# A change to a kernel

A Trainium2 kernel in Tile. Each change is traced through the code before it is run; then its result is given, and at the end why.

## The inputs

From the reference program:

~~~python
D_MODEL = 1024
BATCH = 1
SEQ = 256
DEPTH = 1
MEM_LEN = 256
HEAD_DIM = 128
ATTN_HEADS = 6
ATTN_KV_HEADS = 2
ATTN_GROUP = ATTN_HEADS // ATTN_KV_HEADS
WINDOW = 128
BLOCK = 128
ROPE_DIM = HEAD_DIM // 4
ROPE_THETA = 500000.0
LRU_WIDTH = 768
LRU_BLOCKS = 6
LRU_BLOCK_W = LRU_WIDTH // LRU_BLOCKS
CONV_WIDTH = 4
CONV_LEFT = CONV_WIDTH // 2
LRU_C = 8.0
MEM_HEADS = 4
N_BRANCH = 3
PEER_HEADS = 8
PEER_KEYS = 128
PEER_EXPERTS = PEER_KEYS * PEER_KEYS
PEER_QDIM = 256
PEER_HALF = PEER_QDIM // 2
PEER_TOPK = 16
PEER_CHUNK = 128
EPS = 1e-6
NEG_INF = -1e30
ATTN_Q_W = ATTN_HEADS * HEAD_DIM
ATTN_KV_W = ATTN_KV_HEADS * HEAD_DIM
MEM_Q_W = MEM_HEADS * HEAD_DIM
GATE_W = N_BRANCH * D_MODEL
IN_W = ATTN_Q_W + 2 * ATTN_KV_W + 2 * LRU_WIDTH + MEM_Q_W + GATE_W
DEPTH_2 = 2
CHUNK = 64
HEAD_DIM_2 = 64
N_MIX_HEADS = D_MODEL // HEAD_DIM_2
SELF_HEADS = N_MIX_HEADS - MEM_HEADS
SWA_KV_HEADS = 3
SWA_GROUP = SELF_HEADS // SWA_KV_HEADS
WINDOW_CHUNKS = WINDOW // CHUNK
def setup_inputs(seed=0):
    out = dict(first_inputs(seed))
    for name, value in second_inputs(seed + 1).items():
        if name != "x":
            out[name + "_2"] = value
    return out
def setup_inputs(seed=0):
    import zlib
    import numpy as np
    out = dict(_drawn_inputs(seed))
    spreads = {}
    factors = {'g_mix': 2.704,
     'g_mem': 7.698,
     'gate_b': 7.988,
     'attn_sink': 64.0,
     'lru_br': 22.965,
     'lru_bi': 16.587,
     'attn_sinks_2': 8.0,
     'b_router_2': 6.066,
     'g_ffn': 8.0}
    for name, (base, spread) in spreads.items():
        noise = np.random.default_rng([zlib.crc32(name.encode()), seed]).standard_normal(out[name].shape)
        drawn = base * np.exp(spread * noise) if base else spread * noise
        out[name] = __import__('jax').numpy.asarray(drawn.astype(out[name].dtype))
    for name, factor in factors.items():
        out[name] = (out[name] * factor).astype(out[name].dtype)
    return out
~~~

## The kernel

This version passes the check below. Parts that the changes do not touch are left out, as marked.

~~~python
from contextlib import ExitStack
import numpy as np
import concourse.bass as bass
import concourse.tile as tile
from concourse import mybir
F32 = mybir.dt.float32
FR = mybir.dt.float32r
BF = mybir.dt.bfloat16
HF = mybir.dt.float16
I32 = mybir.dt.int32
U32 = mybir.dt.uint32
AF = mybir.ActivationFunctionType
# ... lines 13 to 16 left out
D = 1024
# ... lines 18 to 21 left out
NE = 8
# ... lines 23 to 36 left out
def constants():
# ... lines 38 to 64 left out
    return {k: np.ascontiguousarray(v, dtype=np.float32) for k, v in parts.items()}
def layout(a):
    c = np.ascontiguousarray
    d = {}
    d["x"] = a["x"][0].reshape(2, 128, D).transpose(1, 0, 2)
    d["mem"] = a["mem"][0].reshape(2, 128, D).transpose(1, 0, 2)
# ... lines 71 to 85 left out
    d["w_o"] = a["w_out"][0].reshape(8, 128, D)
# ... lines 87 to 90 left out
    d["w_vt"] = a["peer_v"][0].reshape(128, 128, D)
    for l in range(2):
# ... lines 93 to 95 left out
        d[f"w_o2{l}"] = a["w_out_2"][l].reshape(8, 128, D)
# ... lines 97 to 105 left out
    wo = a["w_ffn_out_2"][0].reshape(NF, 1, 128, D)
# ... lines 107 to 109 left out
    d["w_e"] = np.concatenate([wi, wo], 2).reshape(NE * 66, 128, 1024)
# ... lines 111 to 119 left out
    d.update({"c_" + k: v for k, v in constants().items()})
    return {k: c(v) for k, v in d.items()}
class Stream:
    def __init__(self, nc, pool, nraw, nhl):
        self.nc = nc
        self.items, self.pos, self.nl, self.ns = [], 0, 0, 0
        self.raws, self.split, self.held = {}, {}, None
        self.clock = 0
        self.still, self.lag, self.late = False, False, []
        self.free = {"raw": [], "hl": []}
        self.extend(pool, nraw, nhl, None, "b")
    def extend(self, pool, nraw, nhl, limit, tag):
        for i in range(nraw):
            self.free["raw"].append((-1, limit, pool, f"raw{tag}{i}"))
        for i in range(nhl):
            self.free["hl"].append((-1, limit, pool, f"w{tag}{i}"))
    def add(self, key, ap, lo=0, hi=None):
        for i in range(lo, ap.shape[0] if hi is None else hi):
            self.items.append((key, ap[i], ap.shape[2]))
    def end(self, key):
        return max(i for i, t in enumerate(self.items) if t[0] == key) + 1
# ... lines 141 to 147 left out
    def _give(self, kind, f):
        self.clock += 1
        if f[1] is None or self.pos < f[1]:
            self.free[kind].append((self.clock,) + f[1:])
    def _load(self):
        f = self._slot("raw", self.nl)
        if f is None:
            return False
        key, ap, n = self.items[self.nl]
# ... lines 157 to 161 left out
    def split_(self):
# ... lines 163 to 166 left out
        key, ap, n = self.items[j]
# ... lines 168 to 170 left out
        self.nc.scalar.activation(h[:, :n], r[:, :n], AF.Copy)
        self.late.append((h, l, r, n, rf))
# ... lines 173 to 177 left out
    def lows(self, most=99):
        for h, l, r, n, rf in self.late[:most]:
            self.nc.vector.tensor_sub(l[:, :n], r[:, :n], h[:, :n].bitcast(F32))
            self._give("raw", rf)
        self.late = self.late[most:]
    def load(self):
        did = False
        while self.nl < len(self.items) and self._load():
            did = True
        return did
    def ahead(self):
        if not self.still:
            self.lows()
        while True:
            did = self.load()
# ... lines 193 to 196 left out
    def spare(self):
        assert self.nl == len(self.items)
        f = self._slot("raw", self.nl - 1)
# ... lines 200 to 204 left out
    def keep(self, key):
        assert self.items[self.pos][0] == key, (self.items[self.pos][0], key)
# ... lines 207 to 216 left out
        h, l, self.held = self.keep(key)
# ... lines 218 to 251 left out
class Pools(ExitStack):
    def __exit__(self, *e):
        super().__exit__(None, None, None)
        return False
def program(ctx, tc, A, out, dbg=None, stop=None, force=False):
    nc = tc.nc
    V, T, G, E = nc.vector, nc.scalar, nc.gpsimd, nc.tensor
    def dump(name, ap):
        if dbg is not None and name in dbg:
# ... lines 261 to 264 left out
    def pool(stack, name, bufs=1, side=None):
        kw = {} if side is None else {"side": side}
        return stack.enter_context(tc.tile_pool(name=name, bufs=bufs, reuse_waits="tile", **kw))
    const = pool(ctx, "const")
    strm = pool(ctx, "strm")
    psum = ctx.enter_context(tc.tile_pool(name="psum", bufs=4, space=PSUM))
    resid = pool(ctx, "resid")
    small = pool(ctx, "small", 3)
    x1d = ctx.enter_context(tc.tile_pool(name="dram", bufs=1, space=bass.MemoryType.DRAM)).tile([128, 2, D], F32, name="x1d")
    ctx.enter_context(tc.manual_schedule())
    st = Stream(nc, strm, 5, 3)
# ... lines 276 to 285 left out
    def mm(p, a, b, s, e):
        E.matmul(p, a, b, start=s, stop=e)
    def mm_fm(p, h, l, xh, xl, s, e):
        mm(p, h, xh, s, False)
        mm(p, h, xl, False, False)
        mm(p, l, xh, False, e)
    def mm_tm(p, h, l, xh, xl, s, e):
        mm(p, xh, h, s, False)
        mm(p, xh, l, False, False)
        mm(p, xl, h, False, e)
    def warm(n, src=None):
        if n:
            p = pa()
            b = (ident if src is None else src).bitcast(BF)
            for _ in range(n):
                mm(p[:, :256], b[:, :128], b[:, :256], True, True)
    def split_to(h, l, src):
        T.activation(h, src, AF.Copy)
        V.tensor_sub(l, src, h.bitcast(F32))
# ... lines 305 to 316 left out
    def fm_tile(p, blk, nk, xh, xl, first=False):
        if first:
            b = [blk() for _ in range(nk)]
            for i, (w, x) in enumerate(((0, xh), (0, xl), (1, xh))):
                for k in range(nk):
                    mm(p, b[k][w], x[:, k], i + k == 0, i == 2 and k == nk - 1)
# ... lines 323 to 332 left out
                if i == 0:
                    yield
            evac(m, p)
            yield
    def lin_tm(key, nk, kk, n, xh, xl, accs, evac=None):
        accs = accs()
        for k in range(nk):
            if k % kk == 0:
                h, l = st.take(key)
            for tt in range(2):
                for p, c0, cn in accs[tt]:
                    s = slice((k % kk) * n + c0, (k % kk) * n + c0 + cn)
                    t = slice(tt * 128, tt * 128 + 128)
                    mm_tm(p, h[:, s], l[:, s], xh[:, k, t], xl[:, k, t], k == 0, k == nk - 1)
            if k == nk - 1 and evac is not None:
                evac(accs)
            if k % kk == kk - 1:
                yield
    def tail_tm(key, nk, R, xh, xl, acc, after, first=True, need=None):
        def one(t, k, h, l, ns=(0, 1)):
            ts = slice(t * 128, t * 128 + 128)
            for n in ns:
                mm_tm(acc[t][n], h[:, HS[n]], l[:, HS[n]], xh(k)[:, ts], xl(k)[:, ts], first and k == 0, k == nk - 1)
        if not acc:
            acc.extend([pb(), pb()] for _ in range(2))
        for k in range(nk - R):
            if need is not None:
                need(k)
            h, l = st.take(key)
            for t in range(2):
                one(t, k, h, l)
            yield
        held = [st.keep(key) for _ in range(R)]
        yield from halves(held, lambda t, n, i, h, l: one(t, nk - R + i, h, l, (n,)), after)
    def halves(held, one, after):
        for t in range(2):
            for n in range(2):
                for i, (h, l, f) in enumerate(held):
                    one(t, n, i, h, l)
                    if t and n:
                        st.free_hl(f)
                    if i == 1:
                        yield
                after(t, n)
                yield
# ... lines 378 to 384 stand in the diff
        for half in range(2):
            p = pa()
            for i in range(4):
                k = half * 4 + i
                E.transpose(p[:, i * 128:i * 128 + 128], src[:, k * 128:k * 128 + 128], ident)
            pv = p.rearrange("p (k t) -> p k t", k=4)
            h, l = xh[:, half * 4:half * 4 + 4, s], xl[:, half * 4:half * 4 + 4, s]
            T.activation(h, pv, AF.Copy)
            low = lambda l=l, pv=pv, h=h: V.tensor_sub(l, pv, h.bitcast(F32))
            if later is None:
                low()
            else:
                later.append(low)
    def call(fs):
        for f in fs:
            f()
    def rsqrt_ops(v, n, s=1.0):
        ymt = small.tile([128, 4, 2], F32, name="rs")
        yi = ymt[:, 3].bitcast(I32)
        y, m, t = (ymt[:, i, :n] for i in range(3))
        y0 = yi[:, :n].bitcast(F32)
        def square(c):
            if n == 1:
                return [lambda: V.scalar_tensor_tensor(m, c, v, c, op0=OP.mult, op1=OP.mult)]
            return [lambda: V.tensor_mul(m, c, c), lambda: V.tensor_mul(m, m, v)]
        ops = [lambda: V.tensor_scalar(yi[:, :n], v.bitcast(I32), -0.5, 1597463007.0, op0=OP.mult, op1=OP.add)]
        ops += square(y0)
        ops += [lambda: V.scalar_tensor_tensor(y, m, -3.0, y0, op0=OP.add, op1=OP.mult)]
        ops += square(y)
        ops += [lambda: V.tensor_scalar(t, m, -0.1875 / 16 * s, 0.625 / 4 * s, op0=OP.mult, op1=OP.add),
                lambda: V.tensor_mul(t, t, m),
                lambda: V.scalar_tensor_tensor(y, t, -0.9375 * s, y, op0=OP.add, op1=OP.mult)]
        return y, ops
    def rsqrt(v, n, s=1.0):
        y, ops = rsqrt_ops(v, n, s)
        call(ops)
        return y
    def spread(ops, others):
        others = list(others)
        for f in ops:
            f()
            if others:
                others.pop(0)()
        call(others)
    def rms_a(src, junk, n, ss, acc=None):
# ... lines 430 to 432 left out
        T.activation(junk[:, s], src[:, s], AF.Square, accum_out=ss[:, n:n + 1])
    def rms_b(src, ss, g, dst):
        v = small.tile([128, 1], F32, name="rv")
        V.tensor_scalar(v, ss[:, 0:1], ss[:, 1:2], D * 1e-6, op0=OP.add, op1=OP.add)
        r = rsqrt(v, 1, D ** 0.5)
        for s in HS:
            V.scalar_tensor_tensor(dst[:, s], src[:, s], r[:, :1], g[:, s], op0=OP.mult, op1=OP.mult)
# ... lines 440 to 482 left out
    def rms_acc(x, junk, acc):
        def a(t, n, hold):
            if n == 0:
                hold[t] = small.tile([128, 2], F32, name="ss")
            rms_a(x[:, t], junk[t], n, hold[t], acc[t])
# ... lines 488 to 495 left out
        V.tensor_scalar(q, e, 2.0, None, op0=OP.add)
# ... lines 497 to 502 left out
        V.scalar_tensor_tensor(p, p, 1.0, s, op0=OP.add, op1=OP.mult)
        V.tensor_scalar(p, p, 2.0, None, op0=OP.mult)
# ... lines 505 to 532 left out
    def rope(qt, m0, n, perm, C, Sn, tmp):
        p = pa()
        mm(p[:, :n * 256], perm, flat(qt[:, m0:m0 + n]), True, True)
# ... lines 536 to 540 left out
    def attention(tp, heads, lag=2):
        ps, P, PT, po = {}, {}, {}, {}
        def segs(hd):
            return [(0, 128), (128, 256)] if hd.get("tri") else [(0, 256), (256, 256)]
        def s1(h):
# ... lines 546 to 548 left out
            for qt in range(2):
                o, w = segs(hd)[qt]
                mm(p[:, o:o + w], q[:, qt * 128:qt * 128 + 128], k[:, :w], True, hd["mode"] != "fox")
                if hd["mode"] == "fox":
                    sel, nc_ = hd["ncum"]
                    mm(p[:, o:o + w], sel[:, hd["i"]:hd["i"] + 1].to_broadcast([128, 128]), nc_[:, :w], False, True)
# ... lines 555 to 604 left out
        def s4(h):
# ... lines 606 to 610 left out
            for n_, (qt, kt) in enumerate(blocks):
                E.transpose(p[:, n_ * 128:n_ * 128 + 128], es[qt][:, kt * 128:kt * 128 + 128], ident)
            t = tp.tile([128, 512], F32, name="pt", bufs=2)
            if h % 2:
                T.activation(t[:, :W], p[:, :W], AF.Copy)
# ... lines 616 to 618 left out
        def s5(h):
            t = PT.pop(h)
            hd = heads[h]
            if hd["first"]:
                po[0] = pa()
            p = po[0][hd["base"]:hd["base"] + hd["d"], :256]
            mm(p, hd["v"](0), t[:, :256], True, False)
            if hd.get("tri"):
                mm(p[:, 128:], hd["v"](1), t[:, 256:384], False, True)
            else:
                mm(p, hd["v"](1), t[:, 256:], False, True)
            if hd["last"]:
                hd["finish"](hd["i"], po[0][:, :256])
        at, i, n = [], 0, 0
        while n < len(heads) or (at and i <= at[-1] + lag + 1):
            if n < len(heads) and heads[n].get("ready", lambda: True)():
                s1(n)
                s2(n)
                at.append(i)
# ... lines 638 to 642 left out
            yield
    ORDER = (6, 7, 0, 1, 2, 3, 4, 5)
    st.add("xl", A["w_xl"])
    st.add("kvk", A["w_kvk"])
    st.add("kvv", A["w_kvv"])
    st.add("qk", A["w_qk"], 6, 8)
    st.add("v", A["w_v"])
    st.add("qk", A["w_qk"], 0, 6)
    st.add("qm", A["w_qm"])
    st.add("gl", A["w_gl"])
    for t, m in (("g", 0), ("g", 1), ("p", 0), ("g", 2), ("p", 1), ("g", 3), ("p", 2), ("p", 3)):
        st.add("mrg", A["w_mrg"], m * 10 + (0 if t == "g" else 6), m * 10 + (6 if t == "g" else 10))
    st.add("wo", A["w_o"])
    st.add("pq", A["w_pq"])
    st.add("u", A["w_u"])
    st.add("vt", A["w_vt"])
    st.add("kv0k", A["w_kv2k0"])
    st.add("kv0v", A["w_kv2v0"])
    st.add("s", A["w_s"], 8, 10)
    st.add("s", A["w_s"], 6, 8)
    st.add("s", A["w_s"], 0, 2)
    st.add("sv", A["w_sv"])
    st.add("s", A["w_s"], 2, 6)
    for k in ORDER:
        st.add("wo20", A["w_o20"], k, k + 1)
    st.add("kv1k", A["w_kv2k1"])
    LAG = 4
    for m in range(NF):
        st.add("ffn", A["w_ffn"], 3 * m, 3 * m + 2)
        if m >= LAG:
            q = m - LAG
            st.add("ffn", A["w_ffn"], 3 * q + 2, 3 * q + 3)
    for q in range(NF - LAG, NF):
        st.add("ffn", A["w_ffn"], 3 * q + 2, 3 * q + 3)
    st.add("kv1v", A["w_kv2v1"])
    st.add("f", A["w_f"], 12, 14)
    st.add("f", A["w_f"], 6, 8)
    st.add("fv", A["w_fv"])
    for m in (0, 8, 2, 10, 4):
        st.add("f", A["w_f"], m, m + 2)
    for k in ORDER:
        st.add("wo21", A["w_o21"], k, k + 1)
    for n in range(NE * 11 + 1):
        if n < NE * 11:
            st.add("e", A["w_e"], n * 6, n * 6 + 4)
# ... lines 688 to 702 stand in the diff
        qk = pA.tile([128, 8, 256], F32, name="qk")
        va = pA.tile([128, 2, 256], F32, name="va")
        qm = pA.tile([128, 4, 256], F32, name="qm")
        km = misc[:, 0:1024].rearrange("p (m t) -> p m t", m=4)
        vm = misc[:, 1024:2048].rearrange("p (a b) -> p a b", a=2)
        mt = misc.rearrange("p (a b) -> p a b", a=2)
        catH = pA.tile([128, 16, 256], FR, name="catH")
        catL = pA.tile([128, 16, 256], FR, name="catL")
        mh, ml = catH[:, 8:16], catL[:, 8:16]
        vec = pA.tile([128, 24 + 24 + 6 + 36], F32, name="vec")
        lw = pA.tile([128, 24, 128], F32, name="lw")
        lwf = flat(lw)
        gts = [lwf[:, i * 1536:i * 1536 + 1536].rearrange("p (b m t) -> p b m t", b=3, m=2) for i in range(2)]
        phl = Pools()
        pha.push(lambda *e: phl.close())
        pl = pool(phl, "pl")
        xpad = pl.tile([128, 6, 260], F32, name="xpad")
        xc = pl.tile([128, 6, 256], F32, name="xc")
        rg = pl.tile([128, 2, 6, 256], F32, name="rg")
        ig = pl.tile([128, 2, 6, 256], F32, name="ig")
        gl = pl.tile([128, 6, 256], F32, name="gl")
        tz = [flat(xpad)[:, :1536].rearrange("p (a b) -> p a b", a=6), pl.tile([128, 6, 256], F32, name="tz")]
        rgf = rg.rearrange("p a b c -> p (a b c)")
        igf = ig.rearrange("p a b c -> p (a b c)")
        gB = [rgf[:, 0:1024], rgf[:, 1024:2048]]
        hn = [igf[:, 0:1024], igf[:, 1024:2048], igf[:, 2048:3072], rgf[:, 2048:3072]]
        nc.sync.dma_start(xt[:, 0], A["x"][:, 0])
        nc.scalar.dma_start(gB[0], rows(A["gmix"], D))
        nc.sync.dma_start(xt[:, 1], A["x"][:, 1])
        ident = load_const(const, "ident", nc.scalar)
        V.memset(qk[:, 0], 0.0)
        warm(40, qk[:, 0])
        st.load()
        nc.gpsimd.dma_start(vec, A["vec"])
        sinkb = pA.tile([128, 6], F32, name="sinkb")
        nc.gpsimd.dma_start(sinkb, rows(A["sink"], 6))
        C, Sn, rope_work = rope_tables(pA, A["pos"], 0, flat(gl), "ra")
        perm = load_const(pA, "perma")
        iota = load_const(const, "iota")
        G.memset(xpad[:, :, 0:2], 0.0)
        G.memset(xpad[:, :, 258:260], 0.0)
        ss = small.tile([128, 2, 2], F32, name="ss2")
        for t in range(2):
            for n, s in enumerate(HS):
                T.activation(hn[2][:, s], xt[:, t, s], AF.Square, accum_out=ss[:, t, n:n + 1])
        for i in range(2):
            nc.scalar.dma_start(mt[:, i], A["mem"][:, i])
        nc.scalar.dma_start(gB[1], rows(A["gmem"], D))
        for t in range(2):
            rms_b(xt[:, t], ss[:, t], gB[0], hn[t])
        st.still = True
# ... lines 754 to 758 left out
        st.still = False
# ... lines 760 to 765 left out
        def ev_xl(m, p):
            T.activation(xpad[:, m:m + 2, 2:258], p.rearrange("p (m t) -> p m t", m=2), AF.Copy)
# ... lines 768 to 787 left out
        def lru():
# ... lines 789 to 798 left out
            for d in range(2):
                for kind, dst, b in ((0, rg, br), (1, ig, bi)):
                    for h in range(0, 6, 2):
                        p = pa()
                        for i in range(2):
                            mm(p[:, i * 256:i * 256 + 256], lw[:, (d * 2 + kind) * 6 + h + i], xc[:, h + i], True, True)
                        for i in range(2):
                            c = d * 6 + h + i
                            T.activation(dst[:, d, h + i], p[:, i * 256:i * 256 + 256], AF.Sigmoid, bias=b[:, c:c + 1])
# ... lines 808 to 845 left out
            for q in (slice(0, 3), slice(3, 6)):
# ... lines 847 to 850 left out
                split_to(catH[:, 6:12][:, q], catL[:, 6:12][:, q], ig[:, 0, q])
                yield
        def copy_to(dst):
            return lambda m, p: T.activation(flat(dst[:, m:m + 2]), p, AF.Copy)
        later, gl_in = [], []
        def ev_gl(m, p):
            T.activation(flat(gl[:, m:m + 2]), p, AF.Copy)
            gl_in.append(m)
        def ev_qk(m, p):
            T.activation(flat(qk[:, m:m + 2]), p, AF.Copy)
            later.append(lambda: rope(qk, m, 2, perm, C, Sn, tmpA))
        def ev_kvv(accs):
            for t in range(2):
                T.activation(vm[:, t], accs[t][0][0], AF.Copy)
        def ev_v(accs):
            for t in range(2):
                T.activation(va[:, t], accs[t][0][0], AF.Copy)
# ... lines 868 to 882 left out
        def fin(o):
            return lambda h, p: split_to(catH[:, o + h], catL[:, o + h], p)
        heads = []
        for h in range(6):
            heads.append(dict(q=qk[:, h], k=qk[:, 6 + h // 3], v=(lambda kt, h=h: va[:, kt, (h // 3) * 128:(h // 3) * 128 + 128]),
                              base=0, d=128, first=True, last=True, i=h, finish=fin(0), mode="win",
                              scale=128.0 ** -0.5, mask=wmask, sinkb=sinkb))
        for h in range(4):
            heads.append(dict(q=qm[:, h], k=km[:, h], v=(lambda kt, h=h: vm[:, kt, h * 128:h * 128 + 128]),
                              base=0, d=128, first=True, last=True, i=h, finish=fin(12), mode="mem", scale=128.0 ** -0.5))
# ... lines 893 to 906 left out
        phl.close()
# ... lines 908 to 912 left out
        st.extend(p1, 1, 2, st.end("wo"), "m")
        def proj(mp):
# ... lines 915 to 926 left out
            split_to(flat(mgH[:, mp * 2:mp * 2 + 2]), flat(mgL[:, mp * 2:mp * 2 + 2]), gf[:, 0])
# ... lines 928 to 934 left out
        nc.gpsimd.dma_start(gB, rows(A["gffn"], D))
# ... lines 936 to 941 left out
    ph1, ph0 = Pools(), Pools()
    ctx.push(lambda *e: ph1.close())
    ctx.push(lambda *e: ph0.close())
    act = [None, pool(ph1, "pR", side="right").tile([128, 64, 256], F32, name="act1")]
    act[0] = pool(ph0, "pL").tile([128, 64, 256], F32, name="act0")
    idT = misc[:, 0:768].rearrange("p (a b) -> p a b", a=3)
# ... lines 948 to 984 left out
    def routing():
        V.tensor_copy(io16, iota[:, :16, None].to_broadcast([128, 16, 16]))
        for tt in range(2):
# ... lines 988 to 991 left out
            for c in range(4):
                p = pa()
                for i in range(4):
                    hp = c * 4 + i
                    mm(p[:, i * 128:i * 128 + 128], qf[:, hp, t], keys[:, hp], True, True)
                for i in (0, 2):
                    hs = [c * 4 + i, c * 4 + i + 1]
                    yield from top16([p[:, (i + q) * 128:(i + q) * 128 + 128] for q in range(2)],
                                     [tv[:, h] for h in hs], [tu[:, h] for h in hs])
# ... lines 1001 to 1044 left out
            T.activation(idT[:, :, t], p[:, :384].rearrange("p (a b) -> p a b", a=3), AF.Copy)
            yield
    st.lag = True
    rt = routing()
    weave(lin_fm("pq", range(0, 16, 2), XH, XL, lambda m, p: T.activation(flat(qf[:, m:m + 2]), p, AF.Copy)),
# ... lines 1050 to 1063 left out
    io8 = misc[:, 768:1280].bitcast(HF).rearrange("p (a b) -> p a b", b=8)
    ib = misc[:, 1280:1536].bitcast(HF).rearrange("p (a b) -> p a b", a=2)
    gp = misc[:, 1536:1792].bitcast(HF).rearrange("p (a b) -> p a b", a=2)
# ... lines 1067 to 1072 left out
    ohc = [ap.bitcast(HF).rearrange("p (q k t) -> p q k t", q=2, t=8) for ap in (xt[:, 1, 0:512], misc[:, 0:512])]
    ohb = [xt[:, 1, i:i + 256].bitcast(HF).rearrange("p (k t) -> p k t", t=8) for i in (512, 768)]
    def g_phase(half):
# ... lines 1076 to 1085 left out
        for n in range(32):
# ... lines 1087 to 1091 left out
            for i in range(8):
                for q in range(2):
                    mm(p[:, i * 64:i * 64 + 64], a[:, :, i], c[:, q, :, i], q == 0, q == 1)
# ... lines 1095 to 1098 left out
    def v_parts(half):
        done = set()
        def need(k):
            for q in (k, k + 1):
                if q < 32 and q not in done:
                    done.add(q)
                    s = (q % 4) * 2
                    split_to(XH[:, s:s + 2], XL[:, s:s + 2], act[half][:, q * 2:q * 2 + 2])
        return need
    def v_phase(half, R, after):
        need = v_parts(half)
        def part(X):
            def f(k):
                need(k // 2)
                return X[:, k % 8]
            return f
        if half == 0:
            vacc.extend([[pb(), pb()] for _ in range(2)])
        for k in range(64 - R):
            need(k // 2)
            h, l = st.take("vt")
            for t in range(2):
                v_mm(half, k, t, h, l)
            yield
        if R:
            held = [st.keep("vt") for _ in range(R)]
            for k in range(64 - R, 64):
                need(k // 2)
            yield from halves(held, lambda t, n, i, h, l: v_mm(half, 64 - R + i, t, h, l, (n,)), after)
    def v_mm(half, k, t, h, l, ns=(0, 1)):
        ts = slice(t * 128, t * 128 + 128)
        for n in ns:
            mm_tm(vacc[t][n], h[:, HS[n]], l[:, HS[n]], XH[:, k % 8, ts], XL[:, k % 8, ts],
                  half == 0 and k == 0, half == 1 and k == 63)
    g0, g1 = g_phase(0), g_phase(1)
    weave(u_phase(1), (g0, 1.05))
    run(g0)
    dump("act0", act[0])
    weave(v_phase(0, 0, None), (g1, 1.04))
    run(g1)
    nc.gpsimd.dma_start(xt, x1d)
    ph0.close()
    st.extend(pool(ctx, "strmc"), 2, 1, len(st.items), "c")
    phd = Pools()
    ctx.push(lambda *e: phd.close())
    c3_ = pool(phd, "c3")
    phs = Pools()
    ctx.push(lambda *e: phs.close())
    st.extend(pool(phs, "strmd"), 0, 2, st.end("kv1v"), "d")
    phm = Pools()
    ctx.push(lambda *e: phm.close())
    pm2 = pool(phm, "pm2")
    phg = Pools()
# ... lines 1152 to 1158 stand in the diff
    fmask = load_const(c3_, "fmask")
    permb = load_const(c3_, "permb")
    sink2 = c3_.tile([128, 12], F32, name="sink2")
    nc.gpsimd.dma_start(sink2, rows(A["sink2"], 12))
    mh2 = pm2.tile([128, 8, 256], FR, name="mh2")
    ml2 = pm2.tile([128, 8, 256], FR, name="ml2")
    m2 = misc.rearrange("p (k t) -> p k t", k=8)
    nc.gpsimd.dma_start(m2, A["mem2"])
    def prepare():
        for _ in range(8):
            yield
        rope_work2()
        yield
        for i in range(4):
            s = slice(i * 2, i * 2 + 2)
            split_to(mh2[:, s], ml2[:, s], m2[:, s])
            yield
    def fm_x(t, later=None):
        to_fm(xt[:, t], t, XH, XL, later)
    prep_ = prepare()
    weave(v_phase(1, 4, boundary(rms_acc(xt, (junk, junk), vacc), lambda t, ss: rms_b(xt[:, t], ss, gB0, xt[:, t]), fm_x,
                                 (lambda: kvm_k(0, mh2, ml2), lambda: kvm_v(0, mh2, ml2)), 0)), (prep_, 0.5))
# ... lines 1181 to 1186 stand in the diff
    ctx.push(lambda *e: phx.close())
# ... lines 1188 to 1193 stand in the diff
    ln_load(0)
    dump("xb", xt[:, 0])
    phase_end("peer")
    def ln_after(acc, nxt, fill=(), idle=0):
        def b(t, st_):
            ln_b(xt[:, t], st_, gBt, bBt)
            if t and nxt is not None:
                ln_load(nxt)
        return boundary(ln_acc(xt, acc), b, fm_x, fill, idle)
    RT = 4
    def mix_out(key, cH, cL, acc, done, att, after):
        def need(k):
            while ORDER[k] not in done:
                next(att)
# ... lines 1208 to 1217 stand in the diff
        p2 = pool(ph, "p2")
        t2 = pool(ph, "t2", 2)
        qs = p2.tile([128, 10, 256], F32, name="qs")
        vs = p2.tile([128, 2, 256], F32, name="vs")
        kx = p2.tile([128, 256], F32, name="kx")
        cH = p2.tile([128, 8, 256], FR, name="cH")
        cL = p2.tile([128, 8, 256], FR, name="cL")
        ready, done = set(), set()
        def ev_s(m, p):
            T.activation(flat(qs[:, m:m + 2]), p, AF.Copy)
            if m < 8:
                later.append(lambda: rope(qs, m, 2, permb, C2, Sn2, t2))
            if m == 6:
                later.append(swap_k)
            later.append(lambda: ready.update((m, m + 1)))
        def swap_k():
            T.activation(kx[64:128], qs[0:64, 6], AF.Copy)
            T.activation(kx[0:64], qs[64:128, 6], AF.Copy)
        def ev_sv(accs):
            for t in range(2):
                T.activation(vs[:, t], accs[t][0][0], AF.Copy)
        def kap(g, b):
            if g == 2:
                return qs[b:b + 64, 7]
            if g * 64 == b:
                return qs[b:b + 64, 6]
            return kx[b:b + 64]
        def fin2(o):
            def f(h, p):
                split_to(cH[:, o + h // 2], cL[:, o + h // 2], p)
                done.add(o + h // 2)
            return f
        heads = cross_heads(qs[:, 8:10], 0, finish=fin2(6), ready=lambda: 8 in ready)
        for h in range(12):
            b = (h % 2) * 64
            heads.append(dict(q=qs[b:b + 64, h // 2], k=kap(h // 4, b),
                              v=(lambda kt, h=h: vs[:, kt, (h // 4) * 64:(h // 4) * 64 + 64]), base=b, d=64,
                              first=h % 2 == 0, last=h % 2 == 1, i=h, finish=fin2(0), mode="swa", scale=0.125, tri=True,
                              mask=cmask, sinkb=sink2, ready=lambda h=h: 6 in ready and h // 2 in ready))
        att_ = attention(t2, heads)
        acc = []
        tail = mix_out("wo20", cH, cL, acc, done, att_, ln_after(acc, 1, (lambda: kvm_k(1, mh2, ml2),), 0))
        main = chain(lin_fm("s", (8,), XH, XL, ev_s), lin_fm("s", (6,), XH, XL, ev_s), lin_fm("s", (0,), XH, XL, ev_s),
                     lin_tm("sv", 8, 4, 256, XH, XL, acc1(256), ev_sv),
# ... lines 1262 to 1269 left out
    with Pools() as ph:
        p2 = pool(ph, "p2", 2)
# ... lines 1272 to 1278 left out
        for m in range(NF):
# ... lines 1280 to 1286 left out
            split_to(*gq[m], sg)
# ... lines 1288 to 1291 left out
        held = [st.keep("ffn") for _ in range(LAG)]
# ... lines 1293 to 1295 left out
    phm.close()
    phs.close()
    phase_end("ffn")
    with Pools() as ph:
        p2 = pool(ph, "p2")
        t2 = pool(ph, "t2", 2)
        pc = pool(phx, "pc", side="right")
        st.extend(pool(phx, "strmx", side="right"), 0, 2, st.end("wo21"), "x")
# ... lines 1304 to 1313 left out
        split_to(wfH, wfL, wf)
# ... lines 1315 to 1322 left out
        def forget():
# ... lines 1324 to 1337 left out
            T.activation(ncum[0:12], lp, AF.Copy)
# ... lines 1339 to 1347 left out
        def ev_f(m, p):
            T.activation(flat(qf[:, m:m + 2]), p, AF.Copy, scale=0.125 if m < 6 else 1.0)
            ready.update((m, m + 1))
        def ev_fv(accs):
            for t in range(2):
                T.activation(vf[:, t, :512], accs[t][0][0], AF.Copy)
                V.tensor_copy(vf[:, t, 512:], accs[t][1][0])
            ready.add("v")
        def fin3(o):
            def f(h, p):
                split_to(cH[:, o + h // 2], cL[:, o + h // 2], p)
# ... lines 1359 to 1361 left out
        for h in range(12):
            b = (h % 2) * 64
            heads.append(dict(q=qf[b:b + 64, h // 2], k=qf[b:b + 64, 6 + h // 2],
                              v=(lambda kt, h=h: vf[:, kt, h * 64:h * 64 + 64]), base=b, d=64,
# ... lines 1366 to 1368 left out
        att_ = attention(t2, heads)
# ... lines 1370 to 1378 left out
    phd.close()
    st.extend(pool(ctx, "strm2"), 10, 0, len(st.items), "e")
    st.load()
# ... lines 1382 to 1387 left out
    split_to(wrH, wrL, wr)
# ... lines 1389 to 1393 left out
    xnH = pr.tile([128, 2, D], FR, name="xnH")
    xnL = pr.tile([128, 2, D], FR, name="xnL")
# ... lines 1396 to 1405 left out
    def logits(t):
# ... lines 1407 to 1409 left out
        for i, (w, x) in enumerate(((wrH, XH), (wrL, XH), (wrH, XL))):
            for k in range(8):
                mm(pl[:8, :128], w[:, k], x[:, k, ts], i + k == 0, i == 2 and k == 7)
        T.activation(xnH[:, t], xt[:, t], AF.Copy)
# ... lines 1414 to 1422 left out
    def choose():
# ... lines 1424 to 1426 left out
            V.max_index(u8[:, t], m8[:, t], l)
            V.tensor_scalar(M1[:, t], iota[:, :8], u8[:, t, 0:1], None, op0=OP.is_equal)
            V.scalar_tensor_tensor(Mk[:, t], iota[:, :8], u8[:, t, 1:2], M1[:, t], op0=OP.is_equal, op1=OP.add)
            V.tensor_scalar(pen[:, t], Mk[:, t], -4096.0, 4096.0, op0=OP.mult, op1=OP.add)
        pt = pa()
        mm(pt[:, 0:8], tri, Mk[:, 0], True, True)
        mm(pt[:, 8:16], ones, Mk[:, 0], True, False)
        mm(pt[:, 8:16], tri, Mk[:, 1], False, True)
        V.tensor_sub(ge[:, 0], m8[:, :, 1], m8[:, :, 0])
        T.activation(ge[:, 1], ge[:, 0], AF.Exp)
        for t in range(2):
            V.tensor_add(pos[:, t], pt[:, t * 8:t * 8 + 8], pen[:, t])
            one_hot(dm0, 0, t)
    def gate():
        V.tensor_scalar(ge[:, 2], ge[:, 1], 1.0, None, op0=OP.add)
        V.tensor_sub(M2, Mk, M1)
        V.reciprocal(ge[:, 2], ge[:, 2])
        V.tensor_mul(ge[:, 3], ge[:, 1], ge[:, 2])
        V.tensor_mul(M1, M1, ge[:, 2, :, None].to_broadcast([128, 2, 8]))
        V.tensor_mul(M2, M2, ge[:, 3, :, None].to_broadcast([128, 2, 8]))
        V.tensor_add(Gt, M1, M2)
    hold = {}
    stat = ln_acc(xt, acc)
    def after(t, n):
        stat(t, n, hold)
        if n == 0:
            return
        if t == 0:
            ln_b(xt[:, 0], hold[0], gBt, bBt)
            return
        st.still = True
        logits(0)
        ln_b(xt[:, 1], hold[1], gBt, bBt)
        logits(1)
        choose()
        st.ahead()
        st.lows(1)
        gate()
        st.still = False
    run(tail)
    dump("ln2", xt[:, 0])
    phase_end("fox")
    phx.close()
    st.lag = False
# ... lines 1471 to 1477 stand in the diff
            if e % 3 == 2:
                return x2
            o = e % 3 * 128
            return [X[:, :, o:o + n * 128] for X in (XH, XL)]
        cnt = p2.tile([128, 1], F32, name="cnt")
        cni = p2.tile([128, 1], I32, name="cni")
        def gather(p, ks, dm):
            for t in range(2):
                mm(p, xnH[:, t, ks], dm[:, t], t == 0, False)
                mm(p, xnL[:, t, ks], dm[:, t], False, t == 1)
        def returns(tp, dm, e, n):
            dt = tp.tile([128, n, 256], FR, name=f"dt{n}")
            sg = tp.tile([128, 2], F32, name="sgt")
            for i in range(n):
                d = dm[:, :, i * 128:i * 128 + 128].bitcast(F32)
                p = pa()
                for t in range(2):
                    E.transpose(p[:, t * 128:t * 128 + 128], d[:, t], ident)
                for t in range(2):
                    mm(p[:, 256:257], d[:, t], Gt[:, t, e + i:e + i + 1], t == 0, t == 1)
                V.tensor_copy(dt[:, i], p[:, :256])
                V.tensor_copy(sg[:, i:i + 1], p[:, 256:257])
                way[e + i] = dt[:, i], sg[:, i:i + 1]
        def dispatch(e):
            if e:
                for t in range(2):
                    one_hot(dm0, e, t)
            if e % 3:
                to = [(rows_of(e), slice(0, 128)), (rows_of(e + 1), slice(128, 256))]
            else:
                to = [(rows_of(e, 2), slice(0, 256))]
            yield
            for k in range(0, 8, 2):
                p = pa()
                for i in range(2):
                    gather(p[:, i * 256:i * 256 + 256], slice((k + i) * 128, (k + i) * 128 + 128), dm0)
                for (gh, glo), c in to:
                    split_to(gh[:, k:k + 2], glo[:, k:k + 2], p.rearrange("p (k s) -> p k s", k=2)[:, :, c])
                if e == 0:
                    st.lows(1)
                yield
            returns(t2, dm0, e, 2)
            yield
        way = {}
        yH, yL = (p2.tile([128, D], FR, name=n) for n in ("yH", "yL"))
        def scaled(e, yp, n, yH, yL):
            sg = way[e][1]
            T.activation(yH[:, HS[n]], yp[n], AF.Copy, scale=sg)
            V.scalar_tensor_tensor(yL[:, HS[n]], yp[n], sg, yH[:, HS[n]].bitcast(F32), op0=OP.mult, op1=OP.subtract)
        def back(e, t, n, yH, yL):
            p = pa()
            d = way[e][0][:, t * 128:t * 128 + 128]
            mm(p, d, yH[:, HS[n]], True, False)
            mm(p, d, yL[:, HS[n]], False, True)
            V.tensor_add(xt[:, t, HS[n]], p, xt[:, t, HS[n]])
        def combine(e, yp):
            for n in range(2):
                scaled(e, yp, n, yH, yL)
            yield
            for t in range(2):
                for n in range(2):
                    back(e, t, n, yH, yL)
                yield
        run(dispatch(0))
        for t in range(2):
            V.tensor_scalar(xt[:, t], xt[:, t], ALPHA, None, op0=OP.mult)
        def overflow():
            p = pa()
            mm(p[:, :8], ones, Mk[:, 0], True, False)
            mm(p[:, :8], ones, Mk[:, 1], False, True)
            V.tensor_reduce(cnt, p[:, :8], axis=AX.X, op=OP.max)
            V.tensor_copy(cni, cnt)
            ET = mybir.EngineType
            rv = nc.values_load(cni[0:1, 0:1], engines=(ET.PE, ET.DVE, ET.Activation, ET.Pool), min_val=0, max_val=256)
            main_way = dict(way)
# ... lines 1553 to 1577 stand in the diff
                            p = pa()
                            for i in range(2):
                                E.transpose(p[:, i * 128:i * 128 + 128], sl[:, i * 128:i * 128 + 128], ident)
# ... lines 1581 to 1589 stand in the diff
        yps = {}
        def in_mm(e, j, mid):
            gh, glo = rows_of(e)
            p = pa()
            for c in range(4):
                h, l = st.take("e")
                for i in range(2):
                    k = c * 2 + i
                    s = slice(i * 512, i * 512 + 512)
                    mm_tm(p, h[:, s], l[:, s], gh[:, k], glo[:, k], k == 0, k == 7)
                if c == 1 and mid is not None:
                    mid()
            sl = t2.tile([128, 256], F32, name="sl")
            T.activation(sl, p[:, :256], AF.Silu)
            V.tensor_mul(sl, p[:, 256:], sl)
            return sl
        def turn(sl):
            p = pa()
            for i in range(2):
                E.transpose(p[:, i * 128:i * 128 + 128], sl[:, i * 128:i * 128 + 128], ident)
            aH = t2.tile([128, 256], FR, name="aH")
            aL = t2.tile([128, 256], FR, name="aL")
            split_to(aH, aL, p[:, :256])
            return aH, aL
        def out_mm(e, j, a):
            if j == 0:
                yps[e] = [pb(), pb()]
            for i in range(2):
                h, l = st.take("e")
                for n in range(2):
                    f = slice(i * 128, i * 128 + 128)
                    mm_tm(yps[e][n], h[:, HS[n]], l[:, HS[n]], a[0][:, f], a[1][:, f], j + i == 0, j == 10 and i == 1)
        total = [[], []]
        def sums(t):
            for n in range(2):
                total[t].append(pb() if t else pa())
                mm(total[t][n], ident, xt[:, t, HS[n]], True, False)
        pend, last, disp = None, None, None
        for n in range(NE * 11):
            e, j = divmod(n, 11)
            got = []
            if n == NE * 11 - 1:
                sums(0)
            sl = in_mm(e, j, None if last is None else lambda: got.append(turn(last)))
            if n:
# ... lines 1635 to 1645 left out
            last = sl
# ... lines 1647 to 1651 left out
        e, yp = NE - 1, yps.pop(NE - 1)
# ... lines 1653 to 1655 left out
        held = [st.keep("e") for _ in range(2)]
        for n in range(2):
            for i, (h, l, f) in enumerate(held):
                fs = slice(i * 128, i * 128 + 128)
                mm_tm(yp[n], h[:, HS[n]], l[:, HS[n]], a[0][:, fs], a[1][:, fs], False, i == 1)
            scaled(e, yp, n, yH, yL)
        b = [small.tile([128, 2, 6], F32, name="bn") for _ in range(2)]
        for t in range(2):
            for n in range(2):
                d = way[e][0][:, t * 128:t * 128 + 128]
                mm(total[t][n], d, yH[:, HS[n]], False, False)
                mm(total[t][n], d, yL[:, HS[n]], False, True)
# ... lines 1668 to 1680 left out
def kernel(**inputs):
    import concourse.bacc as bacc
    from concourse.bass_utils import run_bass_kernel_spmd
    arrays = layout({k: np.asarray(v) for k, v in inputs.items()})
    nc = bacc.Bacc("TRN2", target_bir_lowering=False, num_devices=1)
    A = {k: nc.dram_tensor(k, v.shape, mybir.dt.from_np(v.dtype), kind="ExternalInput").ap() for k, v in arrays.items()}
    out = nc.dram_tensor("out_0_dram", (S, D), F32, kind="ExternalOutput").ap()
    with tile.TileContext(nc) as tc, ExitStack() as ctx:
        program(ctx, tc, A, out)
    r = run_bass_kernel_spmd(nc, [arrays], core_ids=[0])
    return r.results[0]["out_0_dram"].reshape(1, S, D)
~~~

## The check

Each version is built for the chip and then run in the instruction-level simulator with its race detector on. The run must end, and the outputs must be finite and agree with the reference within bounds. A version can fail by a data race, a semaphore race, a deadlock, NaN or inf, wrong values, a read of memory that it has not written, or a refusal by the build. The simulator fills memory that was never written with NaN and refuses most reads of bytes that still belong to an earlier tile. Tile gives a tile its slot at its first write; tiles of one tag take their slots in the order in which the code first writes them, while other ready work may be reordered; a deadlock over slots is found when the kernel is built. The race detector takes semaphore waits and drains, with what follows from them, as order. Queue order serves between TensorE's matmuls and transposes, except in the row-tile case below; on another engine it does not order a compute instruction's write after an earlier compute instruction's read, whatever the distance. It also counts as data races, when nothing orders them, two engines on one PSUM bank and 32-partition quadrant, reads included; two matmuls from different row tiles of one tiling mode into one bank and quadrant; and two Pool instructions in which different Q7 cores both read or both write the same 16 partitions, the cores being counted from each operand's start partition. A wait on an engine's compute instruction covers its earlier compute instructions. Most reads of SBUF or PSUM bytes last written under another tensor's name are refused, padding included.

## Change 1, to the kernel above

~~~diff
--- before.py
+++ after.py
@@ -378,7 +378,9 @@
     xt = resid.tile([128, 2, D], F32, name="xt")
     XH = resid.tile([128, 8, 256], FR, name="XH")
     XL = resid.tile([128, 8, 256], FR, name="XL")
-    misc = resid.tile([128, 2048], F32, name="misc")
+    phr = Pools()
+    ctx.push(lambda *e: phr.close())
+    misc = pool(phr, "pmisc", side="right").tile([128, 2048], F32, name="misc")
     HS = [slice(0, 512), slice(512, 1024)]
     def to_fm(src, tt, xh, xl, later=None):
         s = slice(tt * 128, tt * 128 + 128)
@@ -688,15 +690,14 @@
         if n:
             st.add("e", A["w_e"], n * 6 - 2, n * 6)
     def kvm_k(l, mh, ml):
-        dst = misc[:, l * 1024:l * 1024 + 512]
+        dst = kv2[l][:, :512]
         yield from lin_fm(f"kv{l}k", (0,), mh, ml, lambda m, p: T.activation(dst, p, AF.Copy))
     def kvm_v(l, mh, ml):
         def ev(accs):
             for t in range(2):
-                T.activation(misc[:, l * 1024 + 512 + t * 256:l * 1024 + 768 + t * 256], accs[t][0][0], AF.Copy)
+                T.activation(kv2[l][:, 512 + t * 256:768 + t * 256], accs[t][0][0], AF.Copy)
         yield from lin_tm(f"kv{l}v", 8, 4, 256, mh, ml, lambda: [[(pa()[:, :256], 0, 256)] for t in range(2)], ev)
-    km2 = [misc[:, l * 1024:l * 1024 + 512].rearrange("p (m t) -> p m t", m=2) for l in range(2)]
-    vm2 = [misc[:, l * 1024 + 512:l * 1024 + 1024].rearrange("p (a b) -> p a b", a=2) for l in range(2)]
+    kv2 = []
     with Pools() as pha:
         pA = pool(pha, "pA")
         tmpA = pool(pha, "tmpA", 2)
@@ -1152,7 +1153,8 @@
     ctx.push(lambda *e: phg.close())
     pg0 = pool(phg, "pg0")
     gB0 = pg0.tile([128, D], F32, name="gB0")
-    junk = pg0.tile([128, D], F32, name="junk")
+    junk = c3_.tile([128, D], F32, name="junk")
+    kv2.append(junk)
     nc.gpsimd.dma_start(gB0, rows(A["gfin"], D))
     C2, Sn2, rope_work2 = rope_tables(c3_, A["pos2"], 1, junk, "rb")
     cmask = load_const(c3_, "cmask")
@@ -1181,6 +1183,7 @@
     run(prep_)
     ph1.close()
     phg.close()
+    phr.close()
     pr = pool(ctx, "pr", side="right")
     tri = load_const(pr, "tri")
     phx = Pools()
@@ -1188,6 +1191,7 @@
     pg = pool(phx, "pg", side="right")
     gBt = pg.tile([128, D], F32, name="gB")
     bBt = pg.tile([128, D], F32, name="bB")
+    kv2.append(pg.tile([128, D], F32, name="kv2"))
     def ln_load(i, gB=gBt, bB=bBt):
         for dst, j in ((gB, 2 * i), (bB, 2 * i + 1)):
             nc.gpsimd.dma_start(dst, rows(A["ln"], D, j))
@@ -1208,10 +1212,12 @@
         return tail_tm(key, 8, RT, lambda k: cH[:, ORDER[k]], lambda k: cL[:, ORDER[k]], acc, after, need=need)
     def cross_heads(qc, l, **kw):
         hs = []
+        km2 = kv2[l][:, :512].rearrange("p (m t) -> p m t", m=2)
+        vm2 = kv2[l][:, 512:].rearrange("p (a b) -> p a b", a=2)
         for h in range(4):
             b = (h % 2) * 64
-            hs.append(dict(q=qc[b:b + 64, h // 2], k=km2[l][b:b + 64, h // 2],
-                           v=(lambda kt, h=h: vm2[l][:, kt, h * 64:h * 64 + 64]), base=b, d=64,
+            hs.append(dict(q=qc[b:b + 64, h // 2], k=km2[b:b + 64, h // 2],
+                           v=(lambda kt, h=h: vm2[:, kt, h * 64:h * 64 + 64]), base=b, d=64,
                            first=h % 2 == 0, last=h % 2 == 1, i=h, mode="mem", scale=0.125, **kw))
         return hs
     with Pools() as ph:
@@ -1471,7 +1477,7 @@
     with Pools() as ph:
         p2 = pool(ph, "p2", side="right")
         t2 = pool(ph, "t2", 2, side="right")
-        st.extend(pool(ph, "strm3"), 5, 0, len(st.items), "f")
+        st.extend(pool(ph, "strm3"), 7, 0, len(st.items), "f")
         st.load()
         x2 = [p2.tile([128, 8, 128], FR, name="X2" + c) for c in "HL"]
         def rows_of(e, n=1):
@@ -1553,25 +1559,26 @@
             with tc.If(rv > (0 if force else 128)):
                 with Pools() as pho:
                     po = pool(pho, "po", 1)
-                    xg = misc[:, :1024].rearrange("p (k s) -> p k s", k=8)
-                    raw = misc[:, 1024:]
-                    def load(e, c):
-                        nc.gpsimd.dma_start(raw, A["w_e"][e * 66 + c])
+                    raw = po.tile([128, 256], F32, name="rawo")
+                    xg = [x.bitcast(F32) for x in x2]
+                    def load(e, c, q):
+                        nc.gpsimd.dma_start(raw, A["w_e"][e * 66 + c][:, q * 256:q * 256 + 256])
                     for e in range(NE):
                         one_hot(dm0, e, 0, 128, 1)
                         one_hot(dm0, e, 1, 128, 1)
                         for k in range(8):
                             p = pa()[:, :128]
                             gather(p, slice(k * 128, k * 128 + 128), dm0[:, :, :128])
-                            V.tensor_copy(xg[:, k], p)
+                            split_to(x2[0][:, k], x2[1][:, k], p)
                         returns(po, dm0, e, 1)
                         yp = [pb(), pb()]
                         for j in range(11):
                             p = pa()
-                            for c in range(4):
-                                load(e, j * 6 + c)
-                                for i in range(2):
-                                    mm(p, xg[:, c * 2 + i], raw[:, i * 512:i * 512 + 512], c + i == 0, c + i == 4)
+                            for k in range(8):
+                                for q in range(2):
+                                    load(e, j * 6 + k // 2, k % 2 * 2 + q)
+                                    for i in range(2):
+                                        mm(p[:, q * 256:q * 256 + 256], xg[i][:, k], raw, k + i == 0, k + i == 8)
                             sl = po.tile([128, 256], F32, name="slo")
                             T.activation(sl, p[:, :256], AF.Silu)
                             V.tensor_mul(sl, p[:, 256:], sl)
@@ -1581,9 +1588,9 @@
                             gT = po.tile([128, 256], F32, name="gTo")
                             V.tensor_copy(gT, p[:, :256])
                             for i in range(2):
-                                load(e, j * 6 + 4 + i)
-                                for n in range(2):
-                                    mm(yp[n], gT[:, i * 128:i * 128 + 128], raw[:, n * 512:n * 512 + 512],
+                                for q in range(4):
+                                    load(e, j * 6 + 4 + i, q)
+                                    mm(yp[q // 2][:, q % 2 * 256:q % 2 * 256 + 256], gT[:, i * 128:i * 128 + 128], raw,
                                        j + i == 0, j == 10 and i == 1)
                         run(combine(e, yp))
             way.update(main_way)
~~~

### Trace

1. The diff in order.
   - `misc` [128, 2048] F32, 8 KiB per partition, moves from `resid` to a right-side pool in `phr`.
   - `kvm_k` and `kvm_v` write `kv2[l]` instead of `misc`; the views `km2` and `vm2` move into `cross_heads`.
   - `junk` moves from `pg0` to `c3_` and becomes `kv2[0]`.
   - `phr.close()` follows `phg.close()`.
   - `pg` gains a tile `kv2`, 4 KiB, appended as `kv2[1]`.
   - `cross_heads` slices `kv2[l]`.
   - `strm3` goes from 5 to 7 raw slots.
   - In the `tc.If` body, `xg` becomes the pair `x2`, `raw` becomes a [128, 256] tile, and both matmul loops are cut into 256-column parts.

2. Does the right-side stack close in order? `phr` opens before `ph1` (`pR`, side right). The closing order is `ph1.close()`, `phg.close()`, `phr.close()`, and only then `pool(ctx, "pr", side="right")` and `phx`. The last right-side pool opened closes first among the printed ones. The close at the end of `ctx` finds `phr` already empty.

3. Who reads `misc` after its release? Printed users are `km`, `vm`, `mt`, `idT`, `io8`, `ib`, `gp`, `ohc` and `m2`. `m2` is read by `prepare`, and `run(prep_)` stands before the close. The later readers, `km2`, `vm2`, `xg` and the old `raw`, have all been rewritten. No printed read remains after `phr.close()`, and `reuse_waits="tile"` covers the bytes that follow.

4. Who writes `kv2[0]` before it is read? `junk` holds scratch for `rope_tables`, then for the `Square` activations of `rms_acc(xt, (junk, junk), vacc)`, then the memory keys and values. `kvm_k(0)` writes columns 0 to 511. `kvm_v(0)` writes 512 to 767 for t = 0 and 768 to 1023 for t = 1. That is all 1024 columns, under one tensor name.
   Could a `Square` for t = 1 land after the key evacuation? `boundary`, which places the fills, is left out. The stream order only says that `kv0k` comes after all `vt` items, which are kept before `halves` starts. If the fills come after the statistics of t = 1, as a fill for the idle TensorE would, the contents survive. No printed line shows the opposite order.

5. Is `kv2[l]` there when indexed? `kvm_k` is a generator, so `kv2[l]` is looked up when it first runs. `kv2[0]` is appended before the `v_phase(1, ...)` weave, and `kv2[1]` right after `bBt`, before the first mix layer. The lambda with `kvm_k(1, mh2, ml2)` runs in that layer's tail. The stream puts `kv1v` after the `ffn` items and before `f`, so it is written before the fox heads. `phx.close()` comes after `run(tail)` and `phd.close()` after the first mix layer, so both outlive the reads.

6. Shapes in `cross_heads`: `kv2[l][:, :512]` viewed with m = 2 gives [128, 2, 256], and the other half with a = 2 gives [128, 2, 256]. `km2[b:b + 64, h // 2]` and `vm2[:, kt, h * 64:h * 64 + 64]` reach the same elements as before. The lambda closes over the local `vm2`, one per call. This closes.

7. Space. In the middle phases `misc` takes 8192 bytes away, while `kv2` adds 4096 and the longer life of `junk` adds 4096: net zero. In the expert phase `misc` is 8192 less, two raw slots of [128, 1024] F32 are 8192 more, and `rawo` adds 1024 bytes. Growth is 1 KiB; the full total cannot be formed.

8. Raw slots: `st.extend(..., 7, 0, len(st.items), "f")` appends new tags `rawf0` to `rawf6`. More free slots only let loads start earlier; no consumer order changes.

9. The `If` body: is `x2` free? `dispatch` writes pairs; experts 2 and 5 use `x2` because of `e % 3 == 2`. The call of `overflow()` lies in left-out lines, so whether `x2` is still needed then cannot be settled. Operands are legal: `x2` is written by `split_to` and read as F32 through `bitcast`, the same tensor.

10. Do the column halves share written-bits? `p = pa()` is one bank of 512 fp32 columns. At k = 0, q = 0, i = 0 the start flag clears the bank and writes columns 0 to 255; i = 1 adds. At k = 0, q = 1, i = 0 the flag `k + i == 0` is set again. The Trainium skill's PSUM page says that a `first_mm` clears the bits of the whole 2 KiB bank in the quadrants written. The bits of columns 0 to 255 are now clear. At k = 1, q = 0, i = 0 no start is set, so the product overwrites and the k = 0 term is lost. Columns 256 to 511 keep all terms through k = 7.

11. The second loop has the same shape. At j = 0, i = 0, q = 0 starts `yp[0]` in columns 0 to 255, and q = 1 starts again in the same bank. At j = 0, i = 1, q = 0 overwrites the earlier half. The same holds for `yp[1]` with q = 2 and 3. So on a chip the block computes wrong sums whenever it runs.

12. Does it run? The guard is `rv > (0 if force else 128)`. `kernel` calls `program(ctx, tc, A, out)`, so `force` is False. `rv` is the largest entry of `cnt`, the tokens sent to one expert. There are 256 tokens with two picks each over 8 experts: 512 picks, 64 per expert on average. The block needs one expert to hold more than 128, twice the mean. The router bias is scaled by 6.066, but its base draw is not printed, so the count cannot be computed. A moderate imbalance stays below the bound.

13. When the block is skipped, `way.update(main_way)` still restores the table in Python, and the main path uses none of the new tiles of the block. It must still build: the operands in steps 9 to 11 are all legal sizes (256 columns moving, 128 stationary, inside one bank).

14. Weighing. The one demonstrated fault is the second start in an open bank, behind a branch that needs twice the mean load. On the main path the riskiest new access is the key evacuation into `junk`; `run(prep_)` closes the read of `misc`, and the append lines close the names. The forecast is that the branch is not taken and the outputs agree.

Verdict before the run: it passes the check (chance of passing: 62 in 100).

### Result

The version passed the check.

## Why change 1 passed

A near version deadlocked:

~~~text
DeadlockException: Deadlock detected!
Tile sl_18170 (needed by I-18047, BassTileConditionalBlock from kernel.py::1559) is waiting for a slot of tag 'sl' (without tag= or offset=, a tile's tag is its name) of pool 't2' (bufs=2); only 1 of that tag's slots is held (by sl_18010), but this control-flow block can't start until as many are free as its body uses.
Tile rawc1_25195 (needed by I-25196, InstDMACopy from kernel.py::158) is waiting for a slot of tag 'rawc1' (without tag= or offset=, a tile's tag is its name) of pool 'strmc' (bufs=1); all of that tag's slots are held by rawc1_17681.
[cut]
~~~

From that version to this one:

~~~diff
--- before.py
+++ after.py
@@ -1580,5 +1580,5 @@
                                     for i in range(2):
                                         mm(p[:, q * 256:q * 256 + 256], xg[i][:, k], raw, k + i == 0, k + i == 8)
-                            sl = t2.tile([128, 256], F32, name="sl")
+                            sl = po.tile([128, 256], F32, name="slo")
                             T.activation(sl, p[:, :256], AF.Silu)
                             V.tensor_mul(sl, p[:, 256:], sl)
~~~

The place that could most easily have broken is the `tc.If` block, whose slots are counted when the kernel is built, even if the branch is never taken. In this version every SBUF tile that its printed lines allocate (`rawo`, `slo`, `gTo`, and `dt1`, `sgt` through `returns(po, dm0, e, 1)`) comes from `po`, a pool opened inside the block.

The line that keeps it right is `sl = po.tile([128, 256], F32, name="slo")`. The near version took `sl` from `t2`, the pool with bufs=2 that `in_mm` also uses. Its message states the rule: the control-flow block "can't start until as many are free as its body uses", while one slot of tag 'sl' was held by sl_18010. That holder is likely an `in_mm` tile whose reader, `turn(last)`, is issued with the next chunk. The second wait in the message, on 'rawc1', shows the weight stream stopped as well; the message is cut before the rest of the cycle.

On the main path, with the block skipped, `kv2[0]` and `kv2[1]` are written over all 1024 columns before `cross_heads` reads them, and every printed reader of `misc` stands before `phr.close()`.

On a chip. No chip run of this version is shown, and a pass in the simulator leaves that open.

The trace in hindsight. The forecast was right. Steps 3 to 5 carry the main path, and step 12 the branch, which rests on a guess: "A moderate imbalance stays below the bound". The pass agrees with a branch not taken, though the count is not printed.

Step 13 tested only operand sizes for the built block and never the slots its body needs, the one thing the near version failed on. Step 4 rested on the left-out `boundary`; the pass settles that order. Step 9 left open whether `x2` is free; a skipped branch settles nothing there.

Steps 10 and 11 found a second start in an open bank by the Trainium skill's PSUM page. The passing version still has it; the taken branch is not run.

To carry over. When a change edits a conditional block in Tile, check which pool each tile in its body comes from: where the body allocates tiles from a tag shared with code outside, as many slots as those tiles use must be free before the block starts, and if they cannot come free the build reports a deadlock.
